# A change to a kernel

A Trainium2 kernel in raw Bass. Each change is traced through the code before it is run; then its result is given, and at the end why.

## The inputs

From the reference program:

~~~python
D_MODEL = 1024
BATCH = 1
SEQ = 512
DEPTH = 2
CHUNK = 64
Q_BLOCK = 128
MEM_LEN = 256
MLA_HEADS = 8
QK_NOPE_DIM = 64
QK_ROPE_DIM = 32
V_HEAD_DIM = 64
Q_LORA_RANK = 256
KV_LORA_RANK = 256
MLA_WIDTH = MLA_HEADS * V_HEAD_DIM
CONV_WIDTH = D_MODEL - MLA_WIDTH
CONV_TAPS = 31
IN_COLS = Q_LORA_RANK + KV_LORA_RANK + QK_ROPE_DIM + 2 * CONV_WIDTH
XA_HEADS = 4
XA_HEAD_DIM = D_MODEL // XA_HEADS
FFN_HIDDEN = ((8 * D_MODEL + 3 * 256 - 1) // (3 * 256)) * 256
ALPHA = (2.0 * DEPTH) ** 0.25
BETA = (8.0 * DEPTH) ** -0.25
ROPE_BASE = 10000.0
LN_EPS = 1e-5
RMS_EPS = 1e-6
DEPTH_2 = 1
HEAD_DIM = 64
ATTN_PAIRS = ((128, 1), (512, 4), (2048, 16))
ATTN_GROUPS = 3
ATTN_HEADS_PER_GROUP = 8
ATTN_BLOCK = 64
ROPE_THETA = 10000.0
RET_HEADS = 8
RET_QK_DIM = 64
RET_V_DIM = 128
RET_CHUNK = 128
MOE_GROUPS = 8
MOE_EXPERTS_PER_GROUP = 8
MOE_N_EXPERTS = MOE_GROUPS * MOE_EXPERTS_PER_GROUP
MOE_TOP_K = 2
MOE_HIDDEN = 512
MOE_BLOCK = 128
NORM_EPS = 1e-6
def setup_inputs(seed=0):
    out = dict(first_inputs(seed))
    for name, value in second_inputs(seed + 1).items():
        if name != "x":
            out[name + "_2"] = value
    return out
def setup_inputs(seed=0):
    import zlib
    import numpy as np
    out = dict(_drawn_inputs(seed))
    spreads = {}
    factors = {'mix_b_in': 4.368,
     'mla_q_norm': 8.0,
     'mla_kv_norm': 8.0,
     'conv_dw_b': 3.391,
     'conv_norm_g': 4.239,
     'conv_norm_b': 5.552,
     'norm_mix_w_2': 2.918,
     'b_branch_gate_2': 8.0,
     'ret_gn_w_2': 5.31,
     'norm_moe_w_2': 2.952,
     'moe_b_group_2': 6.906,
     'moe_b_expert_2': 7.187,
     'norm_final_w_2': 2.786}
    for name, (base, spread) in spreads.items():
        noise = np.random.default_rng([zlib.crc32(name.encode()), seed]).standard_normal(out[name].shape)
        drawn = base * np.exp(spread * noise) if base else spread * noise
        out[name] = jnp.asarray(drawn.astype(out[name].dtype))
    for name, factor in factors.items():
        out[name] = (out[name] * factor).astype(out[name].dtype)
    return out
~~~

## The kernel

This version passes the check below. Parts that the changes do not touch are left out, as marked.

~~~python
from contextlib import ExitStack, nullcontext
import numpy as np
import concourse.bass as bass
from concourse import mybir
F32 = mybir.dt.float32
F32R = mybir.dt.float32r
I32 = mybir.dt.int32
BF16 = mybir.dt.bfloat16
F16 = mybir.dt.float16
ALU = mybir.AluOpType
ACT = mybir.ActivationFunctionType
AX = mybir.AxisListType
# ... lines 13 to 18 left out
BANK = 512
# ... lines 20 to 41 left out
EXPERTS = GROUPS * PER_GROUP
# ... lines 43 to 47 left out
FIRST_PIECES = 8
# ... lines 49 to 57 left out
SLOT = KD * BANK // 2
# ... lines 59 to 65 left out
    def then_inc(self, semaphore, by):
        return self
class Lane:
# ... lines 69 to 84 left out
    def lands(self, semaphore, *mark):
        self.net.landed[semaphore] = self.net.landed.get(semaphore, 0) + 16
        self.net.note(mark, (semaphore, self.net.landed[semaphore]))
        return self.net.handles.get(semaphore), 16
# ... lines 89 to 120 left out
    def dma_start(self, *a, **k):
        return self.engine.dma_start(*a, **k) if self.engine is not None else Nothing()
# ... lines 123 to 139 left out
class Net:
    def __init__(self, nc, ctx, a, result):
        self.nc, self.ctx, self.a, self.result = nc, ctx, a, result
        self.handles, self.marks, self.landed, self.bank_of = {}, {}, {}, {}
        self.counting = True
        self.memory()
        self.pieces()
# ... lines 147 to 157 left out
    def semaphores(self):
        for stage in STAGES:
            for lane in LANES:
                if any(v[0] == f"{stage}_{lane}_done" for v in self.marks.values()):
                    self.semaphore(f"{stage}_{lane}_done")
        for name in self.landed:
            self.semaphore(name)
    def semaphore(self, name):
        self.handles[name] = self.ctx.enter_context(self.nc.semaphore(name))
    def sb(self, name, shape, dt=F32):
        return self.ctx.enter_context(self.nc.sbuf_tensor(name, shape, dt))
    def sb_twin(self, name, shape):
        at = (self.nc.sbuf_base + 31) // 32 * 32
        t = self.sb(name, shape)
        self.twins[t.name] = self.nc.alloc_sbuf_tensor_at(f"{name}_rounded", shape, F32R, offset=at)
        assert self.nc.sbuf_base == at + 4 * int(np.prod(shape[1:]))
# ... lines 174 to 412 left out
    def pieces(self):
        a, plan = self.a, []
        def by_columns(label, w, c0, c1, step=2 * P, wants_split=True):
            for c in range(c0, c1, step):
                plan.append((label, w[:, c:min(c + step, c1)].rearrange("(t p) n -> p t n", p=P), wants_split))
        def by_rows(label, w, k0, k1, c0, c1, wants_split=True, step=SLOT // BANK):
            for k in range(k0, k1, step):
                plan.append((label, w[k * P:min(k + step, k1) * P, c0:c1].rearrange("(t p) n -> p t n", p=P), wants_split))
# ... lines 421 to 425 left out
                by_columns("conv gate", w, U0 + CONV + c0, U0 + CONV + c0 + 2 * P)
                by_columns("conv in", w, U0 + c0, U0 + c0 + 2 * P)
            by_columns("memory values", a["xa_w_kv"][layer], D, 2 * D, wants_split=False)
            by_columns("memory keys", a["xa_w_kv"][layer], 0, D, wants_split=False)
            for half in range(2):
                by_rows("mix out", a["mix_w_o"][layer], 0, KD, half * BANK, (half + 1) * BANK)
            by_columns("cross query", a["xa_w_q"][layer], 0, D)
            for half in range(2):
                by_rows("cross out", a["xa_w_o"][layer], 0, KD, half * BANK, (half + 1) * BANK)
            for f0, f1 in ((0, FH), (FH, FT)):
                for f in range(f0, f1, 2):
                    c0, c1 = f * P, min(f + 2, f1) * P
                    by_columns("ffn gate", a["ffn_w_in"][layer], c0, c1)
                    by_columns("ffn up", a["ffn_w_in"][layer], FFN + c0, FFN + c1)
                for half in range(2):
                    by_rows("ffn down", a["ffn_w_down"][layer], f0, f1, half * BANK, (half + 1) * BANK)
        QR0 = 3 * NG * AH * AHD
        KR0 = QR0 + RH * RQK
        VR0 = KR0 + RH * RQK
        GR0 = VR0 + RH * RV
        GT0 = GR0 + RH * RV
        PAIR = 3 * NG * P
        w2in = a["w_in_2"][0]
        for pair in range(AH // 2):
            by_columns("attention qk", a["w_attn_2"], pair * PAIR, pair * PAIR + 2 * NG * P)
            by_rows("attention v", a["w_attn_2"], 0, KD, pair * PAIR + 2 * NG * P, (pair + 1) * PAIR)
        for half in range(2):
            by_rows("retention gate", w2in, 0, KD, GR0 + half * BANK, GR0 + (half + 1) * BANK)
        by_columns("retention q", w2in, QR0, KR0)
        by_columns("retention k", w2in, KR0, VR0)
        for half in range(2):
            by_rows("retention v", w2in, 0, KD, VR0 + half * BANK, VR0 + (half + 1) * BANK)
        for c0 in range(0, D, 2 * P):
            c1 = c0 + 2 * P
            by_columns("attention's gate", w2in, GT0 + c0, GT0 + c1)
            by_columns("attention's branch", a["w_attn_branch_2"][0], c0, c1)
            by_columns("retention's gate", w2in, GT0 + D + c0, GT0 + D + c1)
            by_columns("retention's branch", a["w_ret_branch_2"][0], c0, c1)
        for half in range(2):
            by_rows("mixer out", a["w_out_2"][0], 0, KD, half * BANK, (half + 1) * BANK)
        self.up_pieces, self.down_pieces, self.dense = {}, {}, len(plan)
        whole = lambda name, ex: (name, a[name][0, ex].rearrange("(p t) n -> p t n", p=P), False)
        for ex in range(EXPERTS):
            for name in ("moe_w1_2", "moe_w3_2"):
                label, w, _ = whole(name, ex)
                self.up_pieces.setdefault(ex, {})[name] = [len(plan)]
                plan.append((label, w, False))
            for ready in () if ex == EXPERTS - 2 else (ex,) if ex < EXPERTS - 2 else (ex - 1, ex):
                self.down_pieces[ready] = len(plan)
                plan.append(whole("moe_w2_2", ready))
        self.plan = plan
        self.early = min(n for n, (label, _, _) in enumerate(plan) if label == "attention qk")
        self.split_rank, self.split_piece = {}, []
        for n, (_, _, wants_split) in enumerate(plan):
            if wants_split and n != self.early:
                self.split_rank[n] = len(self.split_piece)
                self.split_piece.append(n)
    def clear_slots(self):
        self.slots = [(f"{i}", s, ()) for i, s in enumerate(self.piece_slots)]
    def add_slot(self, name, slot, *marks):
        self.slots.append((name, slot, marks))
        if len(self.slots) == self.early:
            self.slots.append(("early", self.early_slot, ()))
    def piece_flat(self, n):
        _, t, width = self.plan[n][1].shape
        slot = self.slots[n][1] if n < len(self.slots) else self.piece_slots[0]
        return slot[:, 0:t * width]
    def piece_high(self, n):
        if n == self.early:
            return self.early_high
        flat = self.piece_flat(n)
        return self.high_slots[self.split_rank[n] % 3][:, 0:flat.shape[1]]
    def load_piece(self, e, n):
        name, slot, marks = self.slots[n]
        w = self.plan[n][1]
        for mark in marks:
            e.wait_ge(*self.at(*mark))
        if n == self.up_pieces[EXPERTS - 1]["moe_w3_2"][0]:
            rows = KD // 2
            to = self.expert_piece(n)
# ... lines 506 to 512 stand in the diff
            name, _, marks = self.slots[piece]
            to, w, rows = self.expert_piece(piece), self.plan[piece][1], self.piece_rows(piece) // 2
            halves.append((piece, f"piece_{name}_landed", marks, to, w, rows))
        e.wait_ge(*self.at("half_used", 0))
        for piece, landed, _, to, w, rows in halves:
            e.dma_start(to[:, 0:rows, :], w[:, 0:rows, :]).then_inc(*e.lands(landed, "half_landed", piece))
        for piece, landed, marks, to, w, rows in halves:
            for mark in marks:
                e.wait_ge(*self.at(*mark))
            e.dma_start(to[:, rows:, :], w[:, rows:, :]).then_inc(*e.lands(landed, "landed", piece))
    def split_high(self, e, n):
        before = -1 if n == self.early else self.split_rank[n] - 3
        e.wait_ge(*self.at("landed", n))
        if before >= 0:
            e.wait_ge(*self.at("used", self.split_piece[before]))
        e.activation(self.rounded(self.piece_high(n)), self.piece_flat(n), ACT.Copy).then_inc(*e.tick("high", n))
    def split_low(self, e, n):
        e.wait_ge(*self.at("high", n))
        e.wait_ge(*self.at("landed", n))
        flat = self.piece_flat(n)
        e.tensor_tensor(self.rounded(flat), flat, self.rounded(self.piece_high(n)).bitcast(F32),
                        ALU.subtract).then_inc(*e.tick("split", n))
    def next_piece(self, e, label, splits):
        n = e.cursor
        e.cursor += 1
        assert self.plan[n][0] == label, (label, self.plan[n][0])
        if 0 < n < len(self.plan) - 1 and self.plan[n + 1][2] and n + 1 != self.early:
            splits(e, n + 1)
        return n
    def act_piece(self, e, label):
        self.next_piece(e, label, self.split_high)
    def dve_piece(self, e, label):
        self.next_piece(e, label, self.split_low)
    def pe_piece(self, e, label):
        n = e.cursor
        e.cursor += 1
        assert self.plan[n][0] == label, (label, self.plan[n][0])
        return n
    def piece_cols(self, n, c0, width):
        t = self.piece_rows(n)
        low = self.piece_flat(n).rearrange("p (t n) -> p t n", t=t)
        if not self.plan[n][2]:
            return lambda k: low[:, k, c0:c0 + width]
        high = self.piece_high(n).rearrange("p (t n) -> p t n", t=t)
        return lambda k: (high[:, k, c0:c0 + width], low[:, k, c0:c0 + width])
    def piece_rows(self, n):
        return self.plan[n][1].shape[1]
    def piece_ready(self, n):
        return self.at("split", n) if self.plan[n][2] else self.at("landed", n)
    def release(self, e, n):
        e.also("used", n)
        name, slot, _ = self.slots[n]
        if n != self.early and (len(self.slots) < self.dense or n >= self.dense):
            self.add_slot(name, slot, ("used", n))
    def product(self, e, out, lhs, rhs, kt, first=True, last=True):
        for k in range(kt):
            a_, b_ = lhs(k), rhs(k)
            if isinstance(a_, tuple):
                terms = [(self.rounded(x), self.rounded(y))
                         for x, y in ((a_[0], b_[0]), (a_[0], b_[1]), (a_[1], b_[0]))]
            else:
                terms = [(a_, b_)]
            for n, (x, y) in enumerate(terms):
                ins = e.matmul(out, x, y, start=(first and k == 0 and n == 0),
                               stop=(last and k == kt - 1 and n == len(terms) - 1))
        return ins
    def transposes(self, e, bank, blocks, width=P, lo=0):
        for j, block in enumerate(blocks):
            ins = e.transpose(bank[:, j * width:(j + 1) * width], block, self.ident[lo:lo + width, lo:lo + width])
        return ins
    def x_all(self, k):
        return self.xT[:, k, :], self.xT_low[:, k, :]
    def x_half(self, half):
        at = slice(half * S // 2, (half + 1) * S // 2)
        return lambda k: (self.xT[:, k, at], self.xT_low[:, k, at])
    def two_by_halves_pe(self, e, n, banks, key, marks):
        for half in range(2):
            for c in range(2):
                e.wait_ge(*self.piece_ready(n))
                for i in ((0, 1) if half == 0 else (2, 3)):
# ... lines 593 to 652 left out
    def load_norm(self, e, key, g, b, *before):
# ... lines 654 to 656 left out
        e.dma_start(gain[:, :], g.partition_broadcast(P)).then_inc(*e.lands("norm_param_loads", key, "gain"))
        if b is not None:
            e.dma_start(shift[:, :], b.partition_broadcast(P)).then_inc(*e.lands("norm_param_loads", key, "shift"))
# ... lines 660 to 711 left out
    def project_out_dve(self, e, key, label, kt, scale, normed, x_from, after=None, begun=0, late=0):
        pieces = 2 * len(range(0, kt, SLOT // BANK))
        first = max(pieces // 2, 3 if normed else 0)
# ... lines 715 to 718 left out
        for _ in range(pieces - first - late):
# ... lines 720 to 747 left out
    def setup_act(self, e):
        a = self.a
        e.begin("setup")
        e.dma_start(self.ident[:, :], a["c_ident"]).then_inc(*e.lands("ident_load", "ident_landed"))
# ... lines 752 to 757 left out
        for name, dst, src in (("pos", self.pos_i, a["positions"][0].partition_broadcast(P)),
                               ("freq", self.freq, a["c_freq"]), ("cols", self.cols[:, :], a["cols"]),
                               ("swap_q", self.swap_q[:, :], a["c_swap_q"]), ("mask_q", self.mask_q, a["c_mask_q"])):
            e.dma_start(dst, src).then_inc(*e.lands("setup_loads", "setup_landed", name))
        self.side_loads(e, 0)
        e.dma_start(self.mem_tok, a["mem"][0].rearrange("(t p) d -> p t d", p=P)).then_inc(
            *e.lands("memory_load", "mem_landed"))
# ... lines 765 to 819 left out
    def last_conv_rank(self, layer):
        return self.split_rank[[n for n, (label, _, _) in enumerate(self.plan) if label == "conv in"][(layer + 1) * CT // 2 - 1]]
# ... lines 822 to 1086 left out
    def side_loads(self, e, layer):
        l, a = layer, self.a
        e.dma_start(self.bias_c, a["mix_b_in"][l][0:BANK].partition_broadcast(P)).then_inc(
            *e.lands("side_loads", "bias_landed", l, 0))
        e.dma_start(self.kr_low.rearrange("p (t n) -> p t n", t=KD),
                    a["mix_w_in"][l][:, BANK:BANK + ROPE].rearrange("(t p) n -> p t n", p=P)).then_inc(
            *e.lands("side_loads", "bias_landed", l, 1))
        e.dma_start(self.up_q, a["mla_w_uq"][l].rearrange("(t p) n -> p t n", p=P)).then_inc(
            *e.lands("up_projection_loads", "up_landed", l, "q"))
        e.dma_start(self.up_kv, a["mla_w_ukv"][l].rearrange("(t p) n -> p t n", p=P)).then_inc(
            *e.lands("up_projection_loads", "up_landed", l, "kv"))
    def mixer_act(self, e, layer):
# ... lines 1099 to 1147 left out
        for n in range(len(steps) + 3):
# ... lines 1149 to 1182 left out
            if n == 23:
# ... lines 1184 to 1186 left out
                e.dma_start(self.mem_v, self.mem_v_early).then_inc(*e.lands("memory_values_moved", "mem_v_home", l))
# ... lines 1188 to 1588 left out
    def ffn_act(self, e, layer):
        e.begin(f"ffn{layer}")
        l, at, a = layer, self.at, self.a
        for part, f0, f1 in (("a", 0, FH), ("b", FH, FT)):
# ... lines 1593 to 1605 left out
            if part == "b":
                self.load_norm(e, f"ffn{l}b", a["ln3_g"][l], a["ln3_b"][l], f"cross{l}", "normed", NT - 1)
                if l + 1 == DEPTH:
                    self.split_high(e, self.early)
# ... lines 1610 to 1623 left out
    def ffn_dve(self, e, layer):
        e.begin(f"ffn{layer}")
        l, at = layer, self.at
        for part, f0, f1 in (("a", 0, FH), ("b", FH, FT)):
# ... lines 1628 to 1642 left out
            else:
# ... lines 1644 to 1653 left out
                if l + 1 == DEPTH:
                    self.split_low(e, self.early)
# ... lines 1656 to 1885 left out
    def attention_act(self, e):
# ... lines 1887 to 1889 left out
        e.dma_start(self.masks.bitcast(mybir.dt.uint16), a["c_mask_a"]).then_inc(*e.lands("side_loads", "a_tables", "mask"))
        e.dma_start(self.cos_a, a["c_cos_a"]).then_inc(*e.lands("side_loads", "a_tables", "cos"))
        e.dma_start(self.sin_a, a["c_sin_a"]).then_inc(*e.lands("side_loads", "a_tables", "sin"))
# ... lines 1893 to 2045 left out
    def retention_loads(self, e):
        a = self.a
        e.wait_ge(*self.at("pe", "ay", DIL * (AH // 2 - 1) - 1))
        for name, dst, src in (("ahead", self.ahead, a["c_ahead"]), ("behind", self.behind, a["c_behind"]),
# ... lines 2050 to 2052 left out
            e.dma_start(dst, src).then_inc(*e.lands("side_loads", "r_tables", name))
# ... lines 2054 to 2232 left out
    def retention_pool(self, e):
        e.begin("retention")
        e.dma_start(self.slot_table.rearrange("(b c) o -> b (c o)", c=CAP),
                    self.a["c_no_row"].rearrange("(b c) o -> b (c o)", c=CAP)).then_inc(*e.lands("no_rows", "no_rows"))
# ... lines 2237 to 2288 left out
    def merge_act(self, e):
# ... lines 2290 to 2310 left out
        e.dma_start(self.moe_gain, self.a["norm_moe_w_2"][0].partition_broadcast(P)).then_inc(
            *e.lands("moe_gain_load", "moe_gain_landed"))
# ... lines 2313 to 2398 left out
    def router_act(self, e):
# ... lines 2400 to 2402 left out
        for name, dst, src in (("tri", self.tri, a["c_tri"]),
# ... lines 2404 to 2408 left out
            e.dma_start(dst, src).then_inc(*e.lands("units_load" if name == "tri" else "side_loads", "router_tables", name))
# ... lines 2410 to 2497 left out
    def spread(self, slots):
        return slots.rearrange("p (a d b) -> p d b a", a=4, d=2)
# ... lines 2500 to 2562 left out
    def slots_dve(self, e, n):
# ... lines 2564 to 2578 left out
        e.tensor_copy(self.slot_i[n], self.slot_f[n]).then_inc(*e.tick("slots", n))
# ... lines 2580 to 2634 left out
    def expert_piece(self, n):
        return self.piece_flat(n).rearrange("p (t n) -> p t n", t=self.piece_rows(n))
    def upper(self, pieces):
        views = [self.expert_piece(p) for p in pieces]
        rows = KD // len(views)
        return lambda k: views[k // rows][:, k % rows, :]
    def experts_pe(self, e):
        e.begin("experts")
        last = range(self.dense - 3, self.dense)
        piece = {int(self.slots[n][0]): ("used", n) for n in last}
# ... lines 2645 to 2648 left out
        self.add_slot("tail", self.tail_pair, ("pe", "m_branch", "retention", KD - 1))
        self.add_slot("mT", self.mT_pair, ("merge_out", "summed", 1, NT - 1))
        self.add_slot("01", p01, piece[0], piece[1])
        self.add_slot("20", p2h0, piece[2], high[0])
        self.add_slot("12", h12, high[1], high[2])
        self.add_slot("xT", self.xT[:, :, :].rearrange("p k s -> p (k s)"), ("pe", "router"))
        assert len(self.slots) == self.dense + FIRST_PIECES
        self.gather_pe(e, 0)
        self.rows_T_pe(e, 0)
        self.upper_pe(e, 0)
        self.upper_pe(e, 1)
        self.hidden_T_pe(e, 0)
        self.gather_pe(e, 1)
        self.lower_pe(e, 0)
        self.hidden_T_pe(e, 1)
        self.rows_T_pe(e, 1)
        self.lower_pe(e, 1)
        self.upper_pe(e, 2)
        self.gather_pe(e, 2, (0,))
        self.hidden_T_pe(e, 2)
        self.gather_pe(e, 2, (1,))
        self.lower_pe(e, 2)
        self.slot_index_pe(e)
        self.upper_pe(e, 3)
        self.rows_T_pe(e, 2)
        self.hidden_T_pe(e, 3)
        for n in range(5, EXPERTS - 1):
            self.upper_pe(e, n - 1)
            if n % 2 == 0:
                self.rows_T_pe(e, n // 2)
            self.lower_pe(e, n - 2)
            if n % 2:
                self.gather_pe(e, (n + 1) // 2)
            self.hidden_T_pe(e, n - 1)
        last = EXPERTS - 1
        self.lower_pe(e, last - 2)
        self.upper_pe(e, last - 1)
        self.last_upper_pe(e, last)
        self.lower_pe(e, last - 1)
        self.hidden_T_pe(e, last)
        self.lower_pe(e, last)
    def last_upper_pe(self, e, ex):
        (gate,), (up,) = self.up_pieces[ex]["moe_w1_2"], self.up_pieces[ex]["moe_w3_2"]
        wg, wu = self.upper([gate]), self.upper([up])
        self.banks.take(e, "hidden", ex)
        for half in range(2):
            e.wait_ge(*self.at("xeT", ex // 2, half))
        e.wait_ge(*self.at("landed", gate))
        e.wait_ge(*self.at("last_half"))
        self.hidden_sum_pe(e, ex, wg, wu, range(KD // 2))
        self.hidden_T_pe(e, ex - 1)
        e.wait_ge(*self.at("landed", up))
        self.hidden_sum_pe(e, ex, wg, wu, range(KD // 2, KD))
        self.release(e, gate)
        self.release(e, up)
    def slot_index_pe(self, e):
        bank = self.banks.take(e, "slot_index")
        e.wait_ge(*self.at("slot_rows"))
        e.transpose(bank[:, 0:BLOCKS], self.slot_rows.rearrange("b h c -> b (h c)"), self.ident[0:BLOCKS, 0:BLOCKS]).then_inc(
            *e.tick("pe", "slot_index"))
        self.banks.give(("slot_index",), "slot_index")
    def upper_pe(self, e, ex):
        gate, up = self.up_pieces[ex]["moe_w1_2"], self.up_pieces[ex]["moe_w3_2"]
        for piece in gate + up:
            e.wait_ge(*self.at("landed", piece))
        self.hidden_pe(e, ex, self.upper(gate), self.upper(up))
        for piece in gate + up:
            self.release(e, piece)
    def lower_pe(self, e, ex):
        d = self.down_pieces[ex]
        e.wait_ge(*self.at("landed", d))
        self.out_pe(e, ex, self.expert_piece(d))
        self.release(e, d)
    def rows_act(self, e, q, halves=(0, 1)):
        for half in halves:
            e.wait_ge(*self.at("pe", "rows", q, half))
            e.activation(self.rows[:, half * BANK:(half + 1) * BANK], self.bank("rows", q, half)[:, :],
                         ACT.Copy).then_inc(*e.tick("rows", q, half))
    def silu_act(self, e, n):
        e.wait_ge(*self.at("pe", "hidden", n))
# ... lines 2729 to 2734 stand in the diff
                     ACT.Copy).then_inc(*e.tick("ehidT", n))
    def out_act(self, e, n):
        e.wait_ge(*self.at("pe", "out", n))
        if n >= OUTS:
            e.wait_ge(*self.at("stored", n - OUTS))
# ... lines 2740 to 2745 stand in the diff
            e.wait_ge(*self.at("stored", n - 1))
        e.indirect_dma_start(out=self.y_rows[:, :], in_=self.outs[n % OUTS], in_offset=None,
                             out_offset=bass.IndirectOffsetOnAxis(ap=self.slot_index[:, n:n + 1], axis=0),
                             bounds_check=2 * 2 * S - 1, oob_is_err=False).then_inc(
            *e.lands(f"{semaphore}{n % OUTS}", "stored", n))
    def experts_pool(self, e):
        e.begin("experts")
        e.wait_ge(*self.at("no_rows"))
        e.wait_ge(*self.at("router_tables", "iota"))
        for n in range(2):
            e.wait_ge(*self.at("slots", n))
            for i in range(NT):
                at = n * NT + i
                e.indirect_dma_start(out=self.slot_table[:, :], in_=self.assign[:, at:at + 1], in_offset=None,
                                     out_offset=bass.IndirectOffsetOnAxis(ap=self.slot_i[n][:, i:i + 1], axis=0)).then_inc(
                    *e.lands(f"assigned{at}", "assigned", at))
        for at in range(2 * NT):
            e.wait_ge(*self.at("assigned", at))
        e.dma_start(self.slots_in, self.slot_table.rearrange("(b c) o -> b (c o)", c=CAP)).then_inc(
            *e.lands("slot_table_load", "slot_table"))
        e.wait_ge(*self.at("slot_index"))
        for n in range(EXPERTS):
            self.out_pool(e, n, "rows_sent")
    def gates_act(self, e):
        e.wait_ge(*self.at("g8"))
        e.activation(self.g8, self.g8, ACT.Exp).then_inc(*e.tick("g8_exp"))
        e.wait_ge(*self.at("apart"))
        e.activation(self.v4[5], self.v4[5], ACT.Exp).then_inc(*e.tick("apart_exp"))
    def experts_act(self, e):
        e.begin("experts")
        self.rows_act(e, 0)
        self.silu_act(e, 0)
        self.silu_act(e, 1)
        self.hidden_T_act(e, 0)
        self.rows_act(e, 1)
        self.out_act(e, 0)
        self.hidden_T_act(e, 1)
        self.out_act(e, 1)
        self.gates_act(e)
        self.silu_act(e, 2)
        self.rows_act(e, 2, (0,))
        self.hidden_T_act(e, 2)
        self.rows_act(e, 2, (1,))
        self.out_act(e, 2)
        self.silu_act(e, 3)
        self.hidden_T_act(e, 3)
        for n in range(5, EXPERTS - 1):
            self.silu_act(e, n - 1)
            self.out_act(e, n - 2)
            if n % 2:
                self.rows_act(e, (n + 1) // 2)
            self.hidden_T_act(e, n - 1)
        last = EXPERTS - 1
        self.out_act(e, last - 2)
        self.silu_act(e, last - 1)
        self.hidden_T_act(e, last - 1)
        self.silu_act(e, last)
        self.hidden_T_act(e, last)
        self.out_act(e, last - 1)
        self.out_act(e, last)
    def rows_T_dve(self, e, q):
        for half in range(2):
            e.wait_ge(*self.at("pe", "xeT", q, half))
            e.tensor_copy(self.xeT[q % 2][:, 4 * half:4 * half + 4, :, :].rearrange("p a b c -> p (a b c)"),
                          self.bank("xeT", q, half)[:, :]).then_inc(*e.tick("xeT", q, half))
    def hidden_dve(self, e, n):
        e.wait_ge(*self.at("e_silu", n))
        if n >= 2:
            e.wait_ge(*self.at("pe", "ehidT", n - 2))
        out = self.hids[n % 2].rearrange("p (t a) -> p t a", t=EH // P)
        silu, up = (v.rearrange("p (a t) -> p t a", t=EH // P)
                    for v in (self.silus[n % 2], self.bank("hidden", n)[CAP:2 * CAP, :]))
        e.tensor_tensor(out, silu, up, ALU.mult).then_inc(
            *e.tick("hidden", n))
    def slot_index_dve(self, e):
        e.wait_ge(*self.at("slot_table"))
        for half in range(2):
            e.tensor_scalar(self.spread_room(self.slot_rows[:, half, :]), self.spread(self.slots_in), float(half), None,
                            ALU.add).then_inc(*(e.tick("slot_rows") if half else e.tick()))
        e.wait_ge(*self.at("pe", "slot_index"))
# ... lines 2826 to 2908 left out
    def more_sp(self, e):
        for j in range(MORE):
            for n, (view, name) in enumerate(zip(self.more_views, ("moe_w1_2", "moe_w3_2", "moe_w2_2"))):
# ... lines 2912 to 2919 left out
                e.dma_start(view, src).then_inc(
                    *e.lands("more_landed", "more_landed", j, n))
    def further(self, e, body):
        e.wait_ge(*self.at("more"))
        before, latest = dict(e.seen), e.latest
# ... lines 2925 to 2932 left out
    def combine_act(self, e):
        e.begin("combine")
        e.wait_ge(*self.at("pe", "rows", EXPERTS // 2 - 1, 1))
        e.dma_start(self.last_gain, self.a["norm_final_w_2"].partition_broadcast(P)).then_inc(
            *e.lands("last_norm_load", "last_norm", "gain"))
# ... lines 2938 to 2940 left out
        e.begin("combine")
        for i in range(NT):
            self.root_pool(e, i, 1, "last_norm", i)
    def combine_dve(self, e):
        e.begin("combine")
        for i in range(NT + 1):
            for n in range(2):
                if i < NT:
                    x = self.x_tok[:, i, :]
                    e.wait_ge(*self.at("fetched", i, n))
                    e.wait_ge(*e.own())
                    e.scalar_tensor_tensor(out=x, in0=self.fetched[i, n], scalar=self.moe_gates[n][:, i:i + 1], in1=x,
                                           op0=ALU.mult, op1=ALU.add).then_inc(*e.tick("combined", i, n))
                if i and n == 0:
                    self.rms_arg_dve(e, i - 1, "last_norm")
            if i:
                self.rms_row_dve(e, i - 1, self.results[i - 1], self.last_gain, "last_norm", ("last_norm", "gain"))
    def tensor(self, e):
        self.clear_slots()
        self.banks = Banks(self)
        self.setup_pe(e)
        for layer in range(DEPTH):
            self.mixer_pe(e, layer)
            self.cross_pe(e, layer)
            self.ffn_pe(e, layer)
        self.attention_pe(e)
        self.retention_pe(e)
        self.merge_pe(e)
        self.router_pe(e)
        self.experts_pe(e)
        self.three = self.slots[len(self.plan):len(self.plan) + 3]
        self.more_views = [s.rearrange("p (t n) -> p t n", n=n) for (_, s, _), n in zip(self.three, (EH, EH, D))]
        self.further(e, self.more_pe)
    def scalar(self, e):
        self.setup_act(e)
        for layer in range(DEPTH):
            self.mixer_act(e, layer)
            self.cross_act(e, layer)
            self.ffn_act(e, layer)
        self.attention_act(e)
        self.retention_act(e)
        self.merge_act(e)
        self.router_act(e)
        self.experts_act(e)
        self.further(e, self.more_act)
        self.combine_act(e)
    def vector(self, e):
        self.setup_dve(e)
        for layer in range(DEPTH):
            self.mixer_dve(e, layer)
            self.cross_dve(e, layer)
            self.ffn_dve(e, layer)
        self.attention_dve(e)
        self.retention_dve(e)
        self.merge_dve(e)
        self.router_dve(e)
        self.experts_dve(e)
        self.further(e, self.more_dve)
        self.combine_dve(e)
    def gpsimd(self, e):
        self.setup_pool(e)
        for layer in range(DEPTH):
            self.mixer_pool(e, layer)
            self.cross_pool(e, layer)
            self.ffn_pool(e, layer)
        self.attention_pool(e)
        self.retention_pool(e)
        self.router_pool(e)
        self.experts_pool(e)
        self.further(e, self.more_pool)
        self.combine_pool(e)
        e.wait_ge(*self.at("written", NT - 1))
    def sync(self, e):
        last_up = max(n for n, (label, _, _) in enumerate(self.plan) if label == "ffn up")
        for i, n in ((0, 0), (1, None), (2, 1), (3, None)):
            e.dma_start(self.x_tok[:, i, :], self.a["x"][0, i * P:(i + 1) * P, :]).then_inc(
                *e.lands(f"x{i}_load", "x_landed", i))
            if n is not None:
                self.load_piece(e, n)
        reused = self.dense + FIRST_PIECES
# ... lines 3021 to 3027 stand in the diff
                self.load_piece(e, self.early)
                for mark in self.x_marks("xT_cross1"):
                    e.wait_ge(*self.at(*mark))
                e.dma_start(self.mix_gain, self.a["norm_mix_w_2"][0].partition_broadcast(P)).then_inc(
                    *e.lands("mix_gain_load", "mix_gain_landed"))
        self.further(e, self.more_sp)
        e.wait_ge(*self.at("stored", EXPERTS - 1))
        for (i, n), f in self.fetched.items():
            row = 2 * (n * S + i * P)
            e.dma_start(f, self.y_rows[row:row + 2 * P, :].rearrange("(p h) d -> p (h d)", h=2)).then_inc(
                *e.lands(f"rows_fetched{i}_{n}", "fetched", i, n))
        for i in range(NT):
            e.wait_ge(*self.at("last_norm", "rms", i))
            e.dma_start(self.result[0, i * P:(i + 1) * P, :], self.results[i]).then_inc(*e.lands("stores", "written", i))
    def count(self):
        self.run([Lane(self, name, None) for name in ("tensor", "scalar", "vector", "gpsimd", "sync")])
        self.counting = False
        self.semaphores()
        self.landed = {}
    def run(self, lanes):
        for lane, program in zip(lanes, (self.tensor, self.scalar, self.vector, self.gpsimd, self.sync)):
            program(lane)
def both_blocks(nc, a, result):
    with ExitStack() as ctx:
        net = Net(nc, ctx, a, result)
        net.count()
        block = ctx.enter_context(nc.Block())
        @block.tensor
        def _(e):
            net.tensor(Lane(net, "tensor", e))
        @block.scalar
        def _(e):
            net.scalar(Lane(net, "scalar", e))
        @block.vector
        def _(e):
            net.vector(Lane(net, "vector", e))
        @block.gpsimd
        def _(e):
            net.gpsimd(Lane(net, "gpsimd", e))
        @block.sync
        def _(e):
            net.sync(Lane(net, "sync", e))
def constants():
    f = np.float32
    def swap(blocks, size):
        m = np.zeros((size, size), f)
        for lo, half in blocks:
            for j in range(half):
                m[lo + half + j, lo + j] = -1.0
                m[lo + j, lo + half + j] = 1.0
        return m
    c = {"c_ident": np.eye(P, dtype=f),
         "c_swap_q": swap([(lo, ROPE // 2) for lo in range(0, P, ROPE)], P)}
    inv = (np.float32(10000.0) ** (-np.arange(0, ROPE, 2, dtype=f) / np.float32(ROPE))).astype(f)
    c["c_freq"] = np.tile(inv, 2 * P // ROPE)[:, None].copy()
    mask = np.zeros((P, S), f)
    mask[:KV_CHUNK, S - KV_CHUNK:] = NEG
    c["c_mask_q"] = mask
    token = np.arange(S).reshape(-1, DIL).T.reshape(-1)
    masks = np.zeros((P, NT * S + 2 * P), np.uint16)
    minus = np.uint16(np.array([NEG], f).view(np.uint32)[0] >> 16)
    lane = np.arange(P)
    (w0, _), (w1, d1), (w2, d2) = WINDOWS
    for r in range(DIL):
        far = np.abs((DIL * lane + r)[:, None] - token[None, :]) > w0 // 2
        masks[:, r * S:(r + 1) * S][far] = minus
    apart = DIL * (lane[:, None] - lane[None, :])
    masks[:, NT * S:NT * S + P][(apart % d1 != 0) | (np.abs(apart) > w1 // 2)] = minus
    masks[:, NT * S + P:][(apart % d2 != 0) | (np.abs(apart) > w2 // 2)] = minus
    c["c_mask_a"] = masks
    inv = (1.0 / (np.float32(10000.0) ** (np.arange(0, AHD, 2, dtype=f) / np.float32(AHD)))).astype(f)
    ang = (np.arange(S, dtype=f)[None, :] * inv[lane % (AHD // 2)][:, None]).astype(f)
    cos, sin = np.cos(ang).astype(f), np.sin(ang).astype(f)
    sin[lane % AHD >= AHD // 2] *= -1.0
    c["c_cos_a"], c["c_sin_a"] = np.ascontiguousarray(cos[:, token]), np.ascontiguousarray(sin[:, token])
    col = np.arange((2 * NT - 1) * P)[None, :]
    rel = DIL * (col % P - lane[:, None]) + col // P - (NT - 1)
    c["c_ahead"] = np.maximum(rel, 0).astype(np.float16)
    c["c_behind"] = np.maximum(-rel, 0).astype(np.float16)
    c["c_tri"] = (lane[:, None] < lane[None, :]).astype(f)
# ... lines 3108 to 3132 left out
_DIRECT = ["x", "mem", "positions", "mix_w_in", "mix_b_in", "mla_w_uq", "mla_w_ukv", "mix_w_o",
           "ln1_g", "ln1_b", "xa_w_q", "xa_w_kv", "xa_w_o", "ln2_g", "ln2_b", "ffn_w_in", "ffn_w_down",
           "ln3_g", "ln3_b", "norm_mix_w_2", "w_in_2", "ret_gn_w_2", "w_attn_branch_2", "w_ret_branch_2",
           "w_out_2", "norm_moe_w_2", "moe_w1_2", "moe_w3_2", "moe_w2_2", "norm_final_w_2"]
# ... lines 3137 to 3150 left out
def kernel(**inputs):
# ... lines 3152 to 3155 left out
    dram = {n[3:]: nc.dram_tensor(n, v.shape, mybir.dt.from_np(v.dtype), kind="ExternalInput").ap()
# ... lines 3157 to 3161 left out
~~~

## The check

Each version is built for the chip and then run in the instruction-level simulator with its race detector on. The run must end, and the outputs must be finite and agree with the reference within bounds. A version can fail by a data race, a semaphore race, a deadlock, NaN or inf, wrong values, a read of memory that it has not written, or a refusal by the build. The simulator fills memory that was never written with NaN and refuses most reads of bytes that still belong to an earlier tile. The race detector takes semaphore waits and drains, with what follows from them, as order. Queue order serves between TensorE's matmuls and transposes, except in the row-tile case below; on another engine it does not order a compute instruction's write after an earlier compute instruction's read, whatever the distance. It also counts as data races, when nothing orders them, two engines on one PSUM bank and 32-partition quadrant, reads included; two matmuls from different row tiles of one tiling mode into one bank and quadrant; and two Pool instructions in which different Q7 cores both read or both write the same 16 partitions, the cores being counted from each operand's start partition. A wait on an engine's compute instruction covers its earlier compute instructions. Most reads of SBUF or PSUM bytes last written under another tensor's name are refused, padding included.

## Change 1, to the kernel above

~~~diff
--- before.py
+++ after.py
@@ -506,7 +506,15 @@
             e.dma_start(to[:, 0:rows, :], w[:, 0:rows, :]).then_inc(*e.lands("last_w3_half_landed", "last_half"))
             e.dma_start(to[:, rows:, :], w[:, rows:, :]).then_inc(*e.lands(f"piece_{name}_landed", "landed", n))
             return
-        e.dma_start(self.piece_flat(n).rearrange("p (t n) -> p t n", t=w.shape[1]), w).then_inc(*e.lands(f"piece_{name}_landed", "landed", n))
+        e.dma_start(self.piece_flat(n).rearrange("p (t n) -> p t n", t=w.shape[1]), w).then_inc(
+            *e.lands(f"piece_{name}_landed" + ("_by_scalar" if self.by_scalar(n) else ""), "landed", n))
+    def by_scalar(self, n):
+        reused = self.dense + FIRST_PIECES
+        return reused + 2 * FIRST_PIECES <= n < len(self.plan) - 2 * FIRST_PIECES and (n - reused) % 2 == 1
+    def loads_act(self, e, *pieces):
+        for n in range(self.dense + FIRST_PIECES, min(len(self.slots), len(self.plan))):
+            if self.by_scalar(n) and self.slots[n][2][0][1] in pieces:
+                self.load_piece(e, n)
     def load_first_reused(self, e, n):
         halves = []
         for piece in (n, n + 1):
@@ -2729,6 +2737,8 @@
         if n >= 2:
             e.wait_ge(*self.at("hidden", n - 2))
         e.activation(self.silus[n % 2], self.bank("hidden", n)[0:CAP, :], ACT.Silu).then_inc(*e.tick("e_silu", n))
+        if n < EXPERTS:
+            self.loads_act(e, *self.up_pieces[n]["moe_w1_2"], *self.up_pieces[n]["moe_w3_2"])
     def hidden_T_act(self, e, n):
         e.wait_ge(*self.at("pe", "ehidT", n))
         e.activation(self.ehidT[n % 2].rearrange("p a b -> p (a b)"), self.bank("ehidT", n)[:, 0:4 * CAP],
@@ -2740,6 +2750,8 @@
         else:
             e.wait_ge(*self.at("slots", 1))
         e.activation(self.outs[n % OUTS], self.bank("out", n)[:, :], ACT.Copy).then_inc(*e.tick("out", n))
+        if n < EXPERTS:
+            self.loads_act(e, self.down_pieces[n])
     def out_pool(self, e, n, semaphore):
         e.wait_ge(*self.at("out", n))
         if n:
@@ -3021,7 +3033,7 @@
         for n in range(2, len(self.plan)):
             if n == reused:
                 self.load_first_reused(e, n)
-            if n in (self.early, reused, reused + 1):
+            if n in (self.early, reused, reused + 1) or self.by_scalar(n):
                 continue
             self.load_piece(e, n)
             if n == last_up:
~~~

### Trace

1. The hunks, in order.
   - `load_piece`: the landing semaphore becomes `piece_{name}_landed_by_scalar` for some pieces. Destination, source and slot waits are unchanged.
   - `by_scalar(n)` and `loads_act(e, *pieces)` are new. The first selects plan indices. The second issues those loads from the scalar lane.
   - `silu_act`: after the SILU, calls `loads_act` with the expert's two up pieces.
   - `out_act`: after the copy into `outs`, calls it with the expert's down piece.
   - `sync`: skips pieces for which `by_scalar` holds.
   No buffer, PSUM bank or shape is added. Each ring slot used by such a piece gains one semaphore.

2. Piece numbers. Write d for `self.dense` and j for n - d. The code uses `EXPERTS` = 64. Expert k has w1 at j=3k, w3 at 3k+1 and w2 at 3k+2. For `ex == EXPERTS - 2` no w2 is planned, and the last expert plans both, so the total is 192. `reused` is j=8, so `by_scalar` means 24 <= j < 176 with j-8 odd: j = 25, 27, ..., 175. The split first pair (j=8, 9) and the last w3 piece (j=189) fall outside. Neither special path is reached from the scalar queue.

3. Which slot does piece j get? `assert len(self.slots) == self.dense + FIRST_PIECES` holds before the first expert release. After it, every `release` with `n >= self.dense` appends `(name, slot, ("used", n))` with a single mark. So piece j takes the slot of release r = j-8. `self.slots[n][2][0][1]` is the number of the released piece, since `add_slot(name, slot, *marks)` stores a tuple of marks. The index is legal, because it is evaluated only after `by_scalar` is true.

4. Release order on the tensor lane:
   - upper 0: r=0,1; upper 1: 2,3; lower 0: 4; lower 1: 5; upper 2: 6,7; lower 2: 8; upper 3: 9,10.
   - n=5: upper 4 gives 11,12 and lower 3 gives 13. n=6: upper 5 gives 14,15 and lower 4 gives 16.
   - In the steady part upper k is 3k-1, 3k and lower k is 3k+4.
   The scalar pieces need odd r from 17 to 167. r=17 is upper 6's gate, r=19 is lower 5, r=21 is upper 7's second piece, and r=167 is upper 56's gate.

5. Is any odd piece never issued, or issued twice? `experts_act` calls `silu_act` for 0 to 3, then `n - 1` for n=5..62 (4 to 61), then 62 and 63. It calls `out_act` for 0, 1, 2, then 3 to 60, 61, 62 and 63. Each expert appears once in each, and each piece is released once, so every selected load is issued exactly once. `up_pieces[n][name]` is a list and is starred; `down_pieces[n]` is an integer passed alone. `if n < EXPERTS` keeps any call with a larger expert number from indexing the dictionaries. Sync drops exactly the same set, by the same predicate.

6. Is `self.slots` complete when the scalar program is traced? `run` goes tensor first, and `both_blocks` defines the tensor block first. `clear_slots` is called only in `tensor`. Thus in both the counting and the emitting trip the scalar lane sees the full list, and `min(len(self.slots), len(self.plan))` cuts off the three entries beyond the plan. The count collects the new names in `self.landed`, `semaphores()` makes their handles, and `self.landed = {}` restarts the values for emission.

7. Do the landing counts remain sound? Before, one slot's semaphore rose once per load. Now sync raises only the plain name and scalar only the suffixed one, so two queues never share a semaphore. `lands` counts each in its own lane's program order. On one suffixed semaphore, the next load waits for `("used", m)` of the slot's last occupant. The tensor lane reached that after its `landed` wait, and earlier occupants of the slot precede it. No two DMAs of one such semaphore are in flight together, which is the hazard the Trainium skill's DMA page warns about. The values 16, 32, ... are therefore unambiguous.

8. Can the scalar order of loads into one slot differ from the slot chain? Scalar calls follow silu and out order. A slot's later occupant depends on a release of its earlier occupant, hence on a later silu or out. Inside one call `range` ascends. The counts match the chain.

9. The write itself. Scalar runs `e.wait_ge(*self.at("used", m))` and then `e.dma_start`. The mark is set by `e.also("used", n)` after the tensor lane's matmuls, so the slot's last reads are over. The tensor lane had itself waited for the previous fill to land, so write after write is ordered too, even where the previous fill came from sync. The reader then waits through `self.at("landed", piece)`, whose mark now names the suffixed semaphore. The read and the write share the same slot view, so no name changes.

10. Deadlock: does the scalar wait depend on something behind it? In `silu_act(n)` the lane has already waited for `("pe", "hidden", n)`, and the released pieces are those of that same product. In `upper_pe` nothing stands between `hidden_pe` and the releases. `out_act(n)` likewise follows `("pe", "out", n)`. The added waits therefore ask for tensor progress needing no later scalar instruction.

11. Does a load come early enough? A middle trip, expert 30:
   - w1 (j=90, r=82) is even and stays on sync.
   - w3 (j=91, r=83) is upper 28's gate: issued in `silu_act(28)`, at n=29, while `upper_pe(30)` is at n=31.
   - w2 (j=92, r=84) stays on sync.
   For expert 31, w1 (j=93, r=85) is lower 27: issued after `out_act(27)`, also at n=29, and needed at n=32. The last, j=175 (w3 of 58), is issued at `silu_act(56)`, n=57, and needed at n=59. First: j=25, w3 of expert 8, issued at `silu_act(6)`, n=7, needed at n=9. Scalar reaches each issue before any of its waits that need the consumer. The `stored` wait in `out_act` concerns an expert `OUTS` back and stood there before. No cycle closes.

12. Can sync stall? Its remaining pieces each wait for their own release in rising r, which never needs a later sync load: in the steady part, w1 of k comes after lower k-4, w2 after upper k-2. Skipping pieces only removes waits. `more_sp` and the final fetches have lost some sync waits, but the fetches wait for `("stored", EXPERTS - 1)`, downstream of tensor work that had waited for every weight load. The body of `more_sp` is partly left out; its target slots are the released `three` entries, and every scalar fill there had been consumed before its release.

13. Legality and room. A plain copy issued by the scalar queue is HWDGE, which the DMA page allows, and the scalar lane already issues many such loads. Cast or transpose is not involved. At most the ring's eight slots gain a semaphore. The total cannot be formed because `STAGES` is left out; 256 exist, and the growth is small.

14. Neighbours on the scalar queue. The loads follow the `e_silu` and `out` activations, whose `tick` precedes them. The DMA touches neither `silus`, `outs` nor any bank, so the queue adds no hazard with them. `lands` does not call `tick`, so the scalar lane's own count is untouched.

15. Weighing. The riskiest new access is the scalar DMA overwriting a ring slot that sync filled and the tensor engine read. It is closed by `e.wait_ge(*self.at(*mark))` on `("used", m)` and the separate `_by_scalar` semaphore. No fault was found in coverage, counting, ordering or progress. What is left is the unprinted bookkeeping of `Lane` and the semaphore total. The forecast is a pass.

Verdict before the run: it passes the check (chance of passing: 91 in 100).

### Result

The version passed the check.

## Why change 1 passed

A near version deadlocked:

~~~text
DeadlockException: Deadlock detected!
simulate(): machine quiescent with 22 timeline(s) still parked — deadlock:
  core 0 I-10903: parked on SemWait { wait: SyncWait { sync_type: semaphore, id: 165, ant_name: Some("piece_low_landed"), wait_mode: sem_ge_imm, wait_value: Some(208), wait_reg: None }, receive_overhead_ns: 12 }
  core 0 I-16712: parked on SemWait { wait: SyncWait { sync_type: semaphore, id: 143, ant_name: Some("experts_tensor_done"), wait_mode: sem_ge_imm, wait_value: Some(6), wait_reg: None }, receive_overhead_ns: 8 }
[cut]
~~~

From that version to this one:

~~~diff
--- before.py
+++ after.py
@@ -507,5 +507,6 @@
             e.dma_start(to[:, rows:, :], w[:, rows:, :]).then_inc(*e.lands(f"piece_{name}_landed", "landed", n))
             return
-        e.dma_start(self.piece_flat(n).rearrange("p (t n) -> p t n", t=w.shape[1]), w).then_inc(*e.lands(f"piece_{name}_landed", "landed", n))
+        e.dma_start(self.piece_flat(n).rearrange("p (t n) -> p t n", t=w.shape[1]), w).then_inc(
+            *e.lands(f"piece_{name}_landed" + ("_by_scalar" if self.by_scalar(n) else ""), "landed", n))
     def by_scalar(self, n):
         reused = self.dense + FIRST_PIECES
~~~

The easiest place to break is the landing count. `lands` adds 16 to `self.net.landed[semaphore]`, a dictionary keyed by semaphore name and shared by all lanes, and records the total as the mark that `at("landed", n)` returns. `run` traces scalar before sync, so under a shared name every scalar load into a slot would be counted before the first sync load, although sync's loads fill the slot first at run time. The suffix `"_by_scalar" if self.by_scalar(n) else ""` gives each queue its own name, so each count follows the issue order of one queue. Within that queue, save for the two halves of j = 8 and of j = 9, the slot's `("used", m)` wait keeps landings one after another.

The near version differs only in lacking that suffix. Its message shows a wait for `piece_low_landed` at 208, which is 13 landings of 16, and another for `experts_tensor_done` at only 6. Likely the tensor engine was waiting, early in the experts, for a value that included scalar loads, while those loads waited for releases only that engine could give. The message does not name the engines.

The rule, that a wait value must follow the order of run-time increments, comes from the code.

On a chip. No chip run of this version is shown, and a pass in the simulator leaves that open.

The trace in hindsight. The forecast was right. Step 7 decided it: with separate names, "sync raises only the plain name and scalar only the suffixed one". Steps 3 to 6 and 8 to 12 support it with the slot chain and the release order; on recount their numbers hold, such as j = 25 to 175 and r = 17 to 167, save one in step 6. It speaks of "the three entries beyond the plan", but the 192 expert releases follow eight first slots, so eight entries lie beyond the plan, of which `self.three` takes three; `min` cuts off all eight, so the conclusion stands. Step 7's "rose once per load" is also inexact: `load_first_reused` raises the slot's semaphore twice for each of j = 8 and 9, both times from sync, which changes nothing in the argument. Step 7 does not mention that scalar is traced before sync, which under a shared name counts every scalar load into a slot before the first sync load. The pass settles the doubts on `Lane` bookkeeping and the semaphore total. Step 12 rested partly on the left-out lines of `more_sp`, and step 13 left the semaphore total unsummed.

To carry over. When some loads move to another queue and a builder counts landings per semaphore name while tracing one engine at a time, check that no name is raised by both queues; otherwise the traced count need not match the run-time order.
